# A change to a kernel

A Trainium2 kernel in raw Bass. Each change is traced through the code before it is run; then its result is given, and at the end why.

## The inputs

From the reference program:

~~~python
D_MODEL = 1024
BATCH = 1
SEQ = 256
DEPTH = 1
ATTN_HEADS = 8
HEAD_DIM = 64
ATTN_W = ATTN_HEADS * HEAD_DIM
MOBA_BLOCK = 256
MOBA_TOPK = 3
Q_CHUNK = 64
POOL_GROUPS = 4
POOL_GROUP_W = 128
POOL_W = POOL_GROUPS * POOL_GROUP_W
POOL_WINDOWS = (2, 4, 8, 16)
NUM_BUCKETS = 32
MAX_DISTANCE = 128
D_FF = 2816
CONV_W = 3
EPS = 1e-6
IN_W = 3 * ATTN_W + POOL_W + 2 * D_MODEL
DEPTH_2 = 2
N_MIXERS = 2
A_Q_HEADS = D_MODEL // HEAD_DIM
A_KV_HEADS = A_Q_HEADS // 4
A_GROUP = A_Q_HEADS // A_KV_HEADS
WINDOW = 128
B_HEADS = D_MODEL // HEAD_DIM
BLOCK = 128
REL_BUCKETS = 32
REL_MAX_DIST = 128
FORGET_BIAS_INIT = 2.0
N_A_LAYERS = (DEPTH_2 + 1) // 2
N_B_LAYERS = DEPTH_2 // 2
A_IN = (A_Q_HEADS + 2 * A_KV_HEADS) * HEAD_DIM
B_IN = 3 * B_HEADS * HEAD_DIM + B_HEADS
_drawn_inputs = setup_inputs
def setup_inputs(seed=0):
    out = dict(first_inputs(seed))
    for name, value in second_inputs(seed + 1).items():
        if name != "x":
            out[name + "_2"] = value
    return out
def setup_inputs(seed=0):
    import zlib
    import numpy as np
    out = dict(_drawn_inputs(seed))
    spreads = {}
    factors = {'ada_b': 3.575,
     'norm1_g': 8.0,
     'q_norm_g': 8.0,
     'k_norm_g': 8.0,
     'rel_bias': 8.0,
     'pool_scale': 8.0,
     'w_branch_attn': 6.409,
     'norm2_g': 8.0,
     'conv_b': 8.0,
     'norm_g_2': 7.436,
     'swa_q_g_2': 8.0,
     'swa_k_g_2': 8.0,
     'swa_sink_2': 64.0,
     'fox_b_f_2': 28.769,
     'fox_q_g_2': 8.0,
     'fox_k_g_2': 8.0}
    for name, (base, spread) in spreads.items():
        noise = np.random.default_rng([zlib.crc32(name.encode()), seed]).standard_normal(out[name].shape)
        drawn = base * np.exp(spread * noise) if base else spread * noise
        out[name] = __import__('jax').numpy.asarray(drawn.astype(out[name].dtype))
    for name, factor in factors.items():
        out[name] = (out[name] * factor).astype(out[name].dtype)
    return out
~~~

## The kernel

This version passes the check below. Parts that the changes do not touch are left out, as marked.

~~~python
from contextlib import ExitStack
import numpy as np
import concourse.bass as bass
from concourse import mybir
F32 = mybir.dt.float32
F32R = mybir.dt.float32r
ALU = mybir.AluOpType
ACT = mybir.ActivationFunctionType
P = 128
D = 1024
T = 256
KD = D // P
FF = 2816
HD = 64
UNIT = 2048
CW = 256
NS = 5
FIT = FF // CW
EPS = 1e-6
NEG = -1e30
LOWEST = -3e38
KINDS = ["moba", "conv", "ffn", "swa", "ffn", "ffn", "fox", "ffn"]
NST = len(KINDS)
NUNITS = {"moba": 24, "conv": 3 * FIT, "ffn": 3 * FIT, "swa": 10, "fox": 16}
W0 = [sum(NUNITS[k] for k in KINDS[:s]) for s in range(NST + 1)]
FFN_NO = [sum(k in ("conv", "ffn") for k in KINDS[:s]) for s in range(NST)]
PLAIN_NO = [sum(k == "ffn" for k in KINDS[:s]) for s in range(NST)]
HEADS = {"moba": 8, "swa": 16, "fox": 16}
HEAD0 = [sum(HEADS.get(k, 0) for k in KINDS[:s]) for s in range(NST)]
OUT_UNITS = {"moba": 20, "swa": 6, "fox": 12}
BLOCKS = {"moba": [1, 0, 2], "swa": [2, 0, 1], "fox": [2, 0, 4, 3, 1, 5]}
NORMED = {"moba": [(0, 0), (0, 1), (1, 0), (1, 1)],
          "swa": [(0, 0), (1, 0), (0, 1), (1, 1), (2, 0), (2, 1)],
          "fox": [(0, 0), (1, 0), (0, 1), (1, 1), (3, 0), (3, 1), (4, 0), (4, 1)]}
VALUES = {"moba": [(2, 0), (2, 1)], "swa": [(0, 0), (0, 1)], "fox": [(2, 0), (2, 1), (5, 0), (5, 1)]}
B0 = [sum(len(BLOCKS.get(k, [])) for k in KINDS[:s]) for s in range(NST)]
N0 = [sum(len(NORMED.get(k, [])) for k in KINDS[:s]) for s in range(NST)]
V0 = [sum(len(VALUES.get(k, [])) for k in KINDS[:s]) for s in range(NST)]
SWITCH = 8
ROWS_FROM = {"swa": 12, "fox": 16}
ROWS_STEP = {"swa": 2, "fox": 7}
# ... lines 42 to 50 stand in the diff
PIECES_AT, SUMS_AT, COLS_AT, GATES_AT = {}, {}, {}, {}
for s0, kind0 in enumerate(KINDS):
    w0, n0 = W0[s0], CHUNKS_IN[s0]
    if kind0 in ("conv", "ffn"):
        from0, over = (2, 26) if n0 > 10 else (3, 27)
        turns, at_sums = [], []
        for c0 in range(n0):
            for p0 in range(4 * c0, 4 * c0 + 4):
                u0 = from0 + (p0 * over // (4 * n0) if n0 > 4 else p0)
                if c0 > 2:
                    u0 = max(u0, at_sums[c0 - 3])
                PIECES_AT[w0 + u0] = PIECES_AT.get(w0 + u0, 0) + 1
            u1 = u0 + 2
            if len(at_sums) > 1 and len(turns) < 2 and u1 >= at_sums[-1] + 2:
                turns.append(u1)
                u1 += 2
            if at_sums:
                u1 = max(u1, at_sums[-1] + 2)
            at_sums.append(u1)
            SUMS_AT[w0 + u1] = 1
            COLS_AT[w0 + min(u1 + 1, 32)] = 1
        turns += [at_sums[-1] + 3 + 3 * i0 for i0 in range(2)][len(turns):]
        GATES_AT[w0 + turns[0]], GATES_AT[w0 + turns[1]] = (s0, 0), (s0, 1)
    elif kind0 == "moba":
        for u0 in (2, 3, 4, 4, 5, 5, 6, 7, 8, 9, 10, 11, 12, 12, 13, 14, 14, 15, 16, 16, 17, 17, 18, 18):
            PIECES_AT[w0 + u0] = PIECES_AT.get(w0 + u0, 0) + 1
# ... lines 77 to 82 stand in the diff
K_IDENT, K_HEADS, K_TRI, K_MASK, K_DUP, K_INV, K_END = 0, 128, 256, 384, 640, 896, 960
WINDOWS = (2, 4, 8, 16)
ROWS_LOADED = 23 * 16
SMALL_LOADED = 9 * 16
def chunk_of(c):
    s, i = divmod(c, len(PARTS))
    return (s, *PARTS[i])
def order_of(s, j, part):
    return W0[s] + FFN_ORDER.index((j, part))
def build(nc, a, consts, buckets, out):
    ctx = ExitStack()
    with ctx:
        def sb(name, shape, dt=F32):
            return ctx.enter_context(nc.sbuf_tensor(name, shape, dt))
        def sem(name):
            return ctx.enter_context(nc.semaphore(name))
        hi = sb("hi", [P, NS, UNIT], F32R)
        lo_base = nc.sbuf_base
        lo = sb("lo", [P, NS, UNIT], F32R)
        raw = nc.alloc_sbuf_tensor_at("raw", [P, NS, UNIT], F32, offset=lo_base)
        ada = sb("ada", [P, 2, 2, 512])
        ada_sum = sb("ada_sum", [P, 3, 512])
        x = sb("x", [P, 2, D])
        h_hi = sb("h_hi", [P, KD, T], F32R)
        h_lo = sb("h_lo", [P, KD, T], F32R)
        QT = sb("QT", [P, 8, T])
        KT = sb("KT", [P, 8, T])
        V = sb("V", [P, 2, D])
        o_base = nc.sbuf_base
        o_hi = sb("o_hi", [P, 8, T], F32R)
        pro_sum = nc.alloc_sbuf_tensor_at("pro_sum", [P, 2048], F32, offset=o_base)
        o_lo = sb("o_lo", [P, 8, T], F32R)
        tb_base = nc.sbuf_base
        TB = sb("TB", [P, 16, T])
        f_rows = nc.alloc_sbuf_tensor_at("f_rows", [P, 16, T], F32R, offset=tb_base)
        sq = sb("sq", [P, 4, T])
        std = sb("std", [P, 2, 512])
        hstd = sb("hstd", [P, 2, 8])
# ... lines 121 to 127 left out
        inverses = sb("inverses", [P, 64])
        ones = sb("ones", [P, P])
        f_w = sb("f_w", [P, KD, 16])
        f_hi = sb("f_hi", [P, 2 * KD, 16], F32R)
        f_lo = sb("f_lo", [P, 2 * KD, 16], F32R)
        gate = sb("gate", [P, D])
        c_act = sb("c_act", [P, 16])
        modc = sb("modc", [P, NST, 24])
        acol = sb("acol", [P, NST, 8])
        pro_cols = sb("pro_cols", [P, 2, 2, 4])
        rms = sb("rms", [P, 2, 5])
        eps = sb("eps", [P, 1])
        stat = sb("stat", [P, 3, 8])
        sink = sb("sink", [P, 16])
        warm = sb("warm", [P, 1])
        fb = sb("fb", [16, 1])
        nsink = sb("nsink", [P, 16])
        rel = sb("rel", [64, 24])
        banks = [ctx.enter_context(nc.psum_tensor(f"bank{b}", [P, 512], F32)) for b in range(8)]
        A, G, M, S = banks[0:4], banks[4:6], banks[6], banks[7]
        P_of = [work[:, 384 * n:384 * n + 384] for n in range(3)]
        PT_of = [work[:, 1152 + 384 * n:1536 + 384 * n] for n in range(2)]
        hid_hi = o_hi[:, 0:6, :].rearrange("p (a b) t -> p a b t", a=3)
        hid_lo = o_lo[:, 0:6, :].rearrange("p (a b) t -> p a b t", a=3)
        cv = QT[:, 0:4, :]
        y = QT[:, 4:8, :].rearrange("p (a b) t -> p a (b t)", a=2)
        sil = KT[:, 0:4, :].rearrange("p (a b) t -> p a b t", a=2)
        prod = KT[:, 4:6, :]
        pool_w = KT[:, 4:6, :].rearrange("p a (b c) -> p (a b) c", b=2)
        rows = TB[:, 0:2, :].rearrange("p a (b c) -> p (a b) c", b=2)
        tables = tn[0:33, 0:3, :].rearrange("p a b -> p (a b)")
        table_rows = KT[0:16, 0:3, :].rearrange("p a b -> p (a b)").rearrange("p (a b) -> p a b", a=2)
        c_rows = std[0:16, 0, 0:P]
        hf = tn[:, :, :].rearrange("p a (b c) -> p (a b) c", b=2)
        fz = ada[0:16, :, :, :].rearrange("p a b c -> p (a b c)").rearrange("p (n t) -> p n t", n=8)
        squares = sq[:, :, :].rearrange("p (a b) c -> p a (b c)", a=2)
        flat = lambda ap: ap.rearrange("p a b -> p (a b)")
        pro = [raw[:, n, :] for n in range(1, 5)] + [
# ... lines 166 to 175 stand in the diff
        def xn(t, h):
            return work[:, D * t + 512 * h:D * t + 512 * (h + 1)]
        scratch = nc.dram_tensor("bias_by_distance", (2, 16, 384), F32).ap()
        scratch_f = nc.dram_tensor("forget_rows", (4, 16, T), F32R).ap()
        raw_full = [sem(f"raw_full{n}") for n in range(NS)]
        pro_full = [sem(f"pro_full{n}") for n in range(8)]
        ada_full = [sem(f"ada_full{n}") for n in range(4)]
        rows_full, small_full, x_full = sem("rows_full"), sem("small_full"), sem("x_full")
        c_full, c_turned = sem("c_full"), sem("c_turned")
        rows_clear = sem("rows_clear")
        bias_out, bias_in = sem("bias_out"), sem("bias_in")
        forget_out, stored = sem("forget_out"), sem("stored")
        ones_set, cols_done, c_done = sem("ones_set"), sem("cols_done"), sem("c_done")
        rows_turned = sem("rows_turned")
        bias_sum, bias_rows = sem("bias_sum"), sem("bias_rows")
        f_hi_done, f_lo_done = sem("f_hi_done"), sem("f_lo_done")
        hi_ready, lo_ready, unit_done = sem("hi_ready"), sem("lo_ready"), sem("unit_done")
        pro_step, pro_turned, pro_added = sem("pro_step"), sem("pro_turned"), sem("pro_added")
        ada_step, ada_used, mod_ready, acol_ready = sem("ada_step"), sem("ada_used"), sem("mod_ready"), sem("acol_ready")
        col_added = sem("col_added")
        gate_turned, gate_ready = sem("gate_turned"), sem("gate_ready")
        acc_done, y_ready, x_ready = sem("acc_done"), sem("y_ready"), sem("x_ready")
        ssq_ready, half_ready = sem("ssq_ready"), sem("half_ready")
        std_ready, rstd_ready = sem("std_ready"), sem("rstd_ready")
        xn_ready, xt_done = sem("xn_ready"), sem("xt_done")
        hf_ready, hhi_ready, h_ready = sem("hf_ready"), sem("hhi_ready"), sem("h_ready")
        group_done, group_copied, group_turned = sem("group_done"), sem("group_copied"), sem("group_turned")
        cv_ready, tap_done, conv_done = sem("cv_ready"), sem("tap_done"), sem("conv_done")
        gu_done, silu_ready, mul_done = sem("gu_done"), sem("silu_ready"), sem("mul_done")
        hid_turned = sem("hid_turned")
        csilu_ready, cmul_done = sem("csilu_ready"), sem("cmul_done")
        hid_hi_done, hid_ready = sem("hid_hi_done"), sem("hid_ready")
        v_ready = sem("v_ready")
        p_ready, sig_ready = sem("p_ready"), sem("sig_ready")
        prod_done, bsq_ready, bsum_done = sem("prod_done"), sem("bsq_ready"), sem("bsum_done")
        bstd_ready, brs_ready, bn_ready = sem("bstd_ready"), sem("brs_ready"), sem("bn_ready")
        bt_done, bk_ready = sem("bt_done"), sem("bk_ready")
# ... lines 213 to 218 left out
        ohi_done, olo_done = sem("ohi_done"), sem("olo_done")
        pool_step, pool_ready, pw_done = sem("pool_step"), sem("pool_ready"), sem("pw_done")
# ... lines 221 to 227 left out
        def product_bank(s, b, t):
            if b < 2:
                return A[2 + b] if t else G[b]
            return (G[0], G[1], M)[(2 * (b - 2) + t) % 3] if KINDS[s] == "fox" else G[t]
# ... lines 232 to 237 left out
        def normed_heads(s, b):
            return 4 if KINDS[s] == "swa" and b == 0 else 8
        def normed_to(s, b, t):
            kind = KINDS[s]
            if kind == "moba":
                dst, n, gain = (KT, 0, 1) if b == 0 else (QT, 0, 0)
            elif kind == "swa":
# ... lines 245 to 248 left out
            if kind != "fox" and b:
                dst = dst[:, :, ::-1]
            return dst, C_GAIN + gain
        def loads_to(w):
            two = [W0[s] + u for s in range(NST) if KINDS[s] == "ffn" for u in range(3 * FIT) if FFN_ORDER[u][1] < 2]
            return w // NS + 1 + sum(u <= w and u % NS == w % NS for u in two)
# ... lines 255 to 269 left out
        def unit_source(s, m):
            kind = KINDS[s]
            if kind == "moba":
# ... lines 273 to 283 left out
            w_in, w_out = ((a["swa_w_in_2"][0], a["swa_w_out_2"][0]) if kind == "swa" else
# ... lines 285 to 297 left out
        def _(sp):
            def raw_of(w, tiles):
                return raw[:, w % NS, :].rearrange("p (k n) -> p k n", k=tiles)
            def free_slot(w):
                if w >= NS:
                    sp.wait_ge(unit_done, w - NS + 1)
                elif w:
# ... lines 305 to 308 left out
            def load_up(s, j, part):
                w = order_of(s, j, part)
                up, _ = ffn_weights(s)
# ... lines 312 to 320 left out
            def load_down(s, j):
                _, down = ffn_weights(s)
# ... lines 323 to 330 left out
            for s, kind in enumerate(KINDS):
                if kind in HEADS:
                    for m in range(NUNITS[kind]):
                        load(W0[s] + m, *unit_source(s, m))
                else:
                    for j, part in FFN_ORDER:
                        if part < 2:
                            load_up(s, j, part)
                        else:
                            load_down(s, j)
            for t in range(2):
                for h in range(2):
                    sp.wait_ge(x_ready, 4 * (NST - 1) + 2 * t + h + 1)
                    sp.dma_start(out[0, P * t:P * (t + 1), 512 * h:512 * (h + 1)],
                                 x[:, t, 512 * h:512 * (h + 1)]).then_inc(stored, 16)
            sp.wait_ge(stored, 64)
        @block.gpsimd
        def _(pool):
            pool.dma_start(mask[:, :], consts[:, K_MASK:K_MASK + 2 * P]).then_inc(small_full, 16)
            pool.dma_start(inverses[:, :], consts[:, K_INV:K_END]).then_inc(small_full, 16)
            pool.dma_start(tables, buckets).then_inc(small_full, 16)
            pool.wait_ge(ones_set, 1)
            pool.dma_start(rel[0:32, 0:8], a["rel_bias"]).then_inc(small_full, 16)
            pool.dma_start(rel[0:32, 8:24], a["rel_bias_2"]).then_inc(small_full, 16)
            pool.dma_start(f_w[:, :, :], all_rows(a["fox_w_in_2"][0])[:, :, 3 * D:3 * D + 16]).then_inc(small_full, 16)
            pool.dma_start(pool_w[:, :, :], a["pool_w"][0].rearrange("g c d -> c g d")).then_inc(small_full, 16)
            over_partitions = lambda ap: bass.AP(tensor=ap.tensor, offset=ap.offset, ap=[[0, P], [1, 16]])
            pool.dma_start(sink[:, :], over_partitions(a["swa_sink_2"][0:1, :])).then_inc(small_full, 16)
            pool.dma_start(fb[:, :], a["fox_b_f_2"].rearrange("a h -> h a")).then_inc(small_full, 16)
            def by_distance(n, heads):
                src = bass.AP(tensor=scratch.tensor, offset=scratch.offset + n * 16 * 384,
                              ap=[[1, P], [384, heads], [1, T]])
                pool.dma_start(TB[:, 0:heads, :], src).then_inc(bias_in, 16)
            next_piece = 0
            def load_pieces(stages):
                nonlocal next_piece
                last = PIECES * sum(CHUNKS_IN[:stages])
# ... lines 368 to 378 stand in the diff
                        pool.wait_ge(pv_done, (8, 24, 40)[before - 1])
                        if before == 1:
                            pool.wait_ge(pool_ready, 4)
                    pool.dma_start(piece_of(n), ada_columns(c)[:, 2 * q:2 * q + 2, :]).then_inc(ada_full[slot], 16)
                    next_piece += 1
            def forget_rows():
                pool.wait_ge(am_done, HEAD0[6])
                nc.gpsimd.memset(f_rows[0:68, :, :].bitcast(F32), 1.0).then_inc(rows_ones, 1)
                pool.wait_ge(rows_ones, 1)
                pool.wait_ge(nft_ready, 4)
                pool.dma_start(scratch_f.rearrange("n h t -> h n t"), f_parts[:, :, :]).then_inc(forget_out, 16)
                pool.wait_ge(forget_out, 16)
                for odd in range(2):
                    for n in range(2):
                        pool.dma_start(f_rows[64 * odd + 2 - 2 * n:64 * odd + 4 - 2 * n, 8 - 8 * n:16 - 8 * n, :],
                                       scratch_f[2 * n:2 * n + 2, odd:16:2, :]).then_inc(bias_in, 16)
            pool.wait_ge(bias_rows, 1)
            for n in range(2):
                heads = (8, 16)[n]
                pool.dma_start(scratch[n, 0:heads, :], table_rows[0:heads, n, :]).then_inc(bias_out, 16)
            pool.wait_ge(bias_out, 32)
            pool.wait_ge(cols_done, 2)
            by_distance(0, 8)
            load_pieces(1)
            pool.wait_ge(merged, 4)
            load_pieces(2)
            by_distance(1, 16)
            load_pieces(6)
            forget_rows()
            load_pieces(NST)
        @block.scalar
        def _(act):
            next_hi = 0
            def split_to(w):
                nonlocal next_hi
                while next_hi <= w and next_hi < W0[-1]:
                    n = next_hi
# ... lines 416 to 549 left out
            def block_values(s, v):
# ... lines 551 to 553 left out
                if s and v == 0:
                    act.wait_ge(ada_step, 2 * PIECES * sum(CHUNKS_IN[:s]))
                src, dst = ((product_bank(s, b, t)[:, CW:2 * CW], V[:, t, 0:CW]) if kind == "swa" else
                            (product_bank(s, b, t)[:, :], V[:, t, 512 * (v // 2):512 * (v // 2 + 1)]))
                nc.scalar.activation(dst, src, ACT.Copy).then_inc(v_ready, 1)
            def exps(s, h):
                n = HEAD0[s] + h
# ... lines 561 to 565 left out
                if KINDS[s] == "swa":
                    ins = nc.scalar.activation(st[:, 6:8], st[:, 2:4], ACT.Exp, bias=sink[:, h:h + 1])
                ins.then_inc(exp_done, 1)
            def pt_copy(s, h):
                n = HEAD0[s] + h
# ... lines 571 to 574 left out
                if KINDS[s] != "fox":
# ... lines 576 to 578 left out
            def out_hi(s, pair):
                n = HEAD0[s] // 2 + pair
                act.wait_ge(pv_done, 2 * n + 2)
                nc.scalar.activation(o_hi[:, pair, :], value_bank(2 * pair), ACT.Copy).then_inc(ohi_done, 1)
            def attention_step(s, t):
                nh = HEADS[KINDS[s]]
# ... lines 585 to 603 left out
            for n, name in enumerate(["q_norm_g", "k_norm_g", "swa_q_g_2", "swa_k_g_2", "fox_q_g_2", "fox_k_g_2"]):
# ... lines 605 to 625 left out
            for s, kind in enumerate(KINDS):
# ... lines 627 to 632 left out
                elif kind == "ffn":
                    for j in range(FIT):
                        ffn_step(s, j)
                elif kind == "moba":
# ... lines 637 to 656 left out
                    for t in range(HEADS[kind] + 3):
# ... lines 658 to 679 left out
                elif kind == "swa":
# ... lines 681 to 700 left out
                    for t in range(HEADS[kind] + 3):
# ... lines 702 to 704 left out
                        elif t == 2:
                            block_evict(s, 4)
                            block_square(s, 5)
                        elif t == 3:
                            block_root(s, 5)
                        elif t == 5:
# ... lines 711 to 713 left out
                        elif t == 17:
                            split_through(s, 11)
                    split_through(s, NUNITS[kind] + 1)
                else:
# ... lines 718 to 742 left out
                    for t in range(HEADS[kind] + 3):
# ... lines 744 to 754 left out
                        elif t in (3, 5, 7, 8, 9, 11):
                            split_through(s, 11 + (3, 5, 7, 8, 9, 11).index(t))
                        elif t == 17:
# ... lines 758 to 760 left out
        def _(dve):
# ... lines 762 to 777 left out
            def pieces(count):
                nonlocal next_piece
                for _ in range(count):
                    n = next_piece
                    c, q = PRO_CHUNKS + n // PIECES, n % PIECES
                    slot, count_to = piece_slot(n)
                    dve.wait_ge(ada_full[slot], 16 * count_to)
                    for i in range(2):
                        ada_op(c, 2 * q + i, piece_of(n)[:, i, :])
                    next_piece += 1
            def columns(count):
                nonlocal next_mod
                for _ in range(count):
                    c = next_mod
                    s, part, half = chunk_of(c)
                    n = 8 * part + 4 * half
                    bias = C_ADAB + 24 * s if s < 2 else C_ADAB2[(s - 2) // 3] + 24 * ((s - 2) % 3)
                    dve.wait_ge(ada_used, c + 1 - PRO_CHUNKS)
                    nc.vector.tensor_reduce(modc[:, s, n:n + 4], M[:, :].rearrange("p (a b) -> p a b", b=P),
                                            mybir.AxisListType.X, ALU.add).then_inc(col_added, 1)
                    dve.wait_ge(col_added, c + 1 - PRO_CHUNKS)
                    nc.vector.tensor_tensor(modc[:, s, n:n + 4], modc[:, s, n:n + 4], cols[:, bias + n:bias + n + 4],
                                            ALU.add).then_inc(mod_ready, 1)
                    if part == 1:
                        gain = (C_N1, C_N2)[s] if s < 2 else C_NG2 + 8 * (s - 2)
                        dve.wait_ge(mod_ready, c + 1)
                        nc.vector.scalar_tensor_tensor(acol[:, s, 4 * half:4 * half + 4], in0=modc[:, s, n:n + 4],
                                                       scalar=1.0, in1=cols[:, gain + 4 * half:gain + 4 * half + 4],
                                                       op0=ALU.add, op1=ALU.mult).then_inc(acol_ready, 1)
                    next_mod += 1
            def split_to(w):
                nonlocal next_lo
                while next_lo <= w and next_lo < W0[-1]:
# ... lines 811 to 815 left out
                    pieces(PIECES_AT.get(n, 0))
                    columns(COLS_AT.get(n, 0))
# ... lines 818 to 925 left out
                    src = src.rearrange("p (a b) -> p a b", b=HD).unsqueeze(2).to_broadcast([P, 4, 2, HD])
                    by = by.unsqueeze(2).unsqueeze(3).to_broadcast([P, 4, 2, HD])
                    nc.vector.tensor_tensor(dst.rearrange("p (a c b) -> p a c b", a=4, c=2), src, by,
                                            ALU.mult).then_inc(bn_ready, 1)
            def max_of(s, h):
                kind = KINDS[s]
                n = HEAD0[s] + h
                st, pr, L = stat[:, n % 3, :], P_of[n % 3], logit_bank(h)
                b0, b1 = (mask[:, P:2 * P], mask[:, :]) if kind == "fox" else (TB[:, h, P:2 * P], TB[:, h, :])
                most = nsink[:, h:h + 1] if kind == "swa" else -LOWEST
                dve.wait_ge(qk_done, n + 1)
                if n >= 3:
                    dve.wait_ge(tr_done, n - 2)
                nc.vector.tensor_tensor_reduce(pr[:, 0:P], L[:, 0:P], b0, -1.0, most, ALU.add, ALU.min, st[:, 2:3])
                nc.vector.tensor_tensor_reduce(pr[:, P:384], L[:, P:384], b1, -1.0, most, ALU.add, ALU.min,
                                               st[:, 3:4]).then_inc(am_done, 1)
            def normalise(s, h):
                n = HEAD0[s] + h
                st, pr = stat[:, n % 3, :], P_of[n % 3]
                dve.wait_ge(exp_done, n + 1)
                if KINDS[s] == "swa":
                    nc.vector.tensor_tensor(st[:, 4:6], st[:, 4:6], st[:, 6:8], ALU.add).then_inc(den_ready, 1)
                    dve.wait_ge(den_ready, HEAD0[s] + 2 * h + 1)
                nc.vector.reciprocal(st[:, 4:6], st[:, 4:6]).then_inc(den_ready, 1)
                dve.wait_ge(den_ready, n + 1 + (h + 1 if KINDS[s] == "swa" else 16 if KINDS[s] == "fox" else 0))
                nc.vector.tensor_scalar(pr[:, 0:P], pr[:, 0:P], st[:, 4:5], None, ALU.mult)
                nc.vector.tensor_scalar(pr[:, P:384], pr[:, P:384], st[:, 5:6], None, ALU.mult).then_inc(nm_done, 1)
            def out_lo(s, pair):
                n = HEAD0[s] // 2 + pair
                dve.wait_ge(ohi_done, n + 1)
                nc.vector.tensor_tensor(o_lo[:, pair, :], value_bank(2 * pair), o_hi[:, pair, :].bitcast(F32),
                                        ALU.subtract).then_inc(olo_done, 1)
            def attention_step(s, t):
                kind = KINDS[s]
                nh = HEADS[kind]
                if t < nh:
                    max_of(s, t)
                if 0 <= t - 1 < nh:
# ... lines 964 to 969 stand in the diff
                ins.then_inc(pool_step, 1)
                dve.wait_ge(pool_step, pool_steps)
            def pool_branch(g):
                w = WINDOWS[g]
                if g:
                    dve.wait_ge(pool_ready, g)
                src = V[:, g // 2, 512 + T * (g % 2):512 + T * (g % 2 + 1)]
                have, shift = src, 1
                n = 0
                while shift < w:
                    nxt = sq[:, n % 2, :]
                    nc.vector.tensor_copy(nxt[:, 0:shift], have[:, 0:shift])
                    step(nc.vector.tensor_tensor(nxt[:, shift:T], have[:, shift:T], have[:, 0:T - shift], ALU.add))
                    have, shift, n = nxt, 2 * shift, n + 1
                mean = sq[:, 2, 0:16]
                step(nc.vector.tensor_tensor(mean, have[:, 0:16], inverses[:, 16 * g:16 * (g + 1)], ALU.mult))
                dst = std[:, g // 2, T * (g % 2):T * (g % 2 + 1)]
                nc.vector.tensor_tensor(dst[:, 0:16], mean, src[:, 0:16], ALU.subtract)
                nc.vector.scalar_tensor_tensor(dst[:, 16:T], in0=have[:, 16:T], scalar=1.0 / w, in1=src[:, 16:T],
                                               op0=ALU.mult, op1=ALU.subtract).then_inc(pool_ready, 1)
            def merge(half, splits):
                base = W0[0]
                flat = lambda ap: ap.rearrange("p a b -> p (a b)")
                pair = (2 * half, 2 * half + 1)
                ma = lambda n: work[:, 1024 * (n % 2):1024 * (n % 2) + 512]
                mb = lambda n: work[:, 1024 * (n % 2) + 512:1024 * (n % 2 + 1)]
                dve.wait_ge(unit_done, base + 17 + 2 * half)
                if half:
                    dve.wait_ge(merged, 2)
                for n in pair:
                    nc.vector.tensor_tensor(ma(n), A[n % 2][:, :], flat(TB[:, 8 + 2 * n:10 + 2 * n, :]),
                                            ALU.mult).then_inc(merge_a, 1)
                split_through(0, splits)
                dve.wait_ge(unit_done, base + 18 + 2 * half)
                for n in pair:
                    gate_p = (QT if n < 2 else KT)[:, 4 + 2 * (n % 2):6 + 2 * (n % 2), :]
                    nc.vector.tensor_tensor(mb(n), A[2 + n % 2][:, :], flat(gate_p), ALU.mult).then_inc(merge_b, 1)
                for n in pair:
# ... lines 1008 to 1057 left out
            for s, kind in enumerate(KINDS):
# ... lines 1059 to 1064 left out
                elif kind == "ffn":
                    for j in range(FIT):
                        ffn_step(s, j)
                elif kind == "moba":
# ... lines 1069 to 1078 left out
                    block_norm(s, 2)
                    block_sums(s, 3)
                    block_norm(s, 3)
                    split_through(s, 6)
                    dve.wait_ge(bias_in, 16)
                    for t in range(HEADS[kind] + 3):
                        attention_step(s, t)
                        if t in (0, 2, 4, 6, 8):
                            split_through(s, 7 + t // 2)
                    dve.wait_ge(p_ready, 2)
                    for r in range(8):
                        split_through(s, 10 + r)
                        if r < 4:
                            pool_branch(r)
                        if r == 6:
                            pm = sq[:, :, :].rearrange("p a b -> p (a b)")
                            ph = o_hi[:, 4:8, :].rearrange("p a b -> p (a b)")
                            pl = o_lo[:, 4:8, :].rearrange("p a b -> p (a b)")
                            dve.wait_ge(ps_ready, 4)
                            nc.vector.tensor_copy(ph, pm).then_inc(phi_done, 1)
                            dve.wait_ge(phi_done, 1)
                            nc.vector.tensor_tensor(pl, pm, ph.bitcast(F32), ALU.subtract).then_inc(pool_split, 1)
                    split_through(s, 18)
                    dve.wait_ge(sig_ready, 8)
                    merge(0, 19)
                    split_through(s, 20)
                    merge(1, 21)
                    split_to(W0[s + 1])
                elif kind == "swa":
                    nc.vector.tensor_scalar(nsink[:, :], sink[:, :], -1.0, None, ALU.mult)
                    block_sums(s, 0)
                    block_norm(s, 0)
                    block_sums(s, 1)
                    split_through(s, 4)
                    block_norm(s, 1)
                    block_sums(s, 2)
                    block_norm(s, 2)
# ... lines 1116 to 1121 stand in the diff
                        if t in (0, 3):
                            block_sums(s, 4 + t // 3)
# ... lines 1124 to 1129 stand in the diff
                    block_norm(s, 0)
                    block_sums(s, 1)
                    split_through(s, 4)
                    block_norm(s, 1)
                    block_sums(s, 2)
                    split_through(s, 5)
                    block_norm(s, 2)
                    dve.wait_ge(fl_done, 1)
                    nc.vector.tensor_scalar(fz[:, 0, :], A[0][0:16, 0:T], fb[:, 0:1], None, ALU.add).then_inc(fz_ready, 1)
                    dve.wait_ge(fz_ready, 1)
                    nc.vector.scalar_tensor_tensor(fz[:, 1, :], in0=fz[:, 0, :], scalar=-1.0, in1=fz[:, 0, :],
                                                   op0=ALU.mult, op1=ALU.min).then_inc(fz_ready, 1)
                    dve.wait_ge(f_ln, 1)
                    nc.vector.scalar_tensor_tensor(fz[:, 4, :], in0=fz[:, 0, :], scalar=0.0, in1=fz[:, 3, :],
                                                   op0=ALU.min, op1=ALU.subtract).then_inc(lf_ready, 1)
                    dve.wait_ge(lf_ready, 1)
                    nc.vector.tensor_tensor_scan(fz[:, 5, :], ones[0:16, 0:1].to_broadcast([16, T]), fz[:, 4, :], 0.0,
                                                 ALU.mult, ALU.add).then_inc(cum_done, 1)
                    block_sums(s, 3)
                    block_norm(s, 3)
                    dve.wait_ge(cum_done, 1)
                    nc.vector.tensor_copy(f_parts[:, 0, :], fz[:, 5, :]).then_inc(nft_ready, 1)
                    dve.wait_ge(nft_ready, 1)
                    nc.vector.tensor_tensor(f_parts[:, 1, :], fz[:, 5, :], f_parts[:, 0, :].bitcast(F32),
                                            ALU.subtract).then_inc(nft_ready, 1)
                    nc.vector.tensor_scalar(f_parts[:, 2, :], f_parts[:, 0, :].bitcast(F32), -1.0, None,
                                            ALU.mult).then_inc(nft_ready, 1)
                    dve.wait_ge(nft_ready, 2)
                    nc.vector.tensor_scalar(f_parts[:, 3, :], f_parts[:, 1, :].bitcast(F32), -1.0, None,
                                            ALU.mult).then_inc(nft_ready, 1)
                    split_through(s, 7)
                    for t in range(HEADS[kind] + 3):
                        attention_step(s, t)
                        if 2 <= t < 6:
                            block_sums(s, t + 2)
                            block_norm(s, t + 2)
                        if t in (0, 1, 3, 4, 6, 8, 9, 10, 12):
# ... lines 1167 to 1171 left out
        def _(pe):
# ... lines 1173 to 1182 left out
            def take(w):
                if w in GATES_AT:
                    gate_rows(*GATES_AT[w])
                sums(SUMS_AT.get(w, 0))
# ... lines 1187 to 1196 left out
            def sums(count):
                nonlocal reduced
                for _ in range(count):
                    c = reduced
                    pe.wait_ge(ada_step, 8 * (c + 1 - PRO_CHUNKS))
                    pe.wait_ge(mod_ready, c)
                    if turned:
                        pe.wait_ge(gate_ready, turned)
                    for i in range(4):
                        ins = nc.tensor.transpose(M[:, P * i:P * (i + 1)], ada_sum[:, c % 3, P * i:P * (i + 1)], ident[:, :])
                    ins.then_inc(ada_used, 1)
                    reduced += 1
# ... lines 1209 to 1224 left out
            def rows_times(w, tiles, xh, xl, t, k0, first, last, s):
                wh, wl = unit_of(w, tiles)
                for h in range(2):
                    for k in range(tiles):
                        start, stop = first and k == 0, last and k == tiles - 1
# ... lines 1230 to 1235 left out
                    if last and 2 * t + h < 3:
# ... lines 1237 to 1244 left out
            def last_downs(s):
                last = FIT - 1
                down(s, last - 1, 0)
                down(s, last, 0)
                down(s, last - 2, 1).then_inc(unit_done, 1)
                down(s, last - 1, 1).then_inc(unit_done, 1)
                if s < NST - 1:
                    turn_x(s + 1, 0)
                down(s, last, 1).then_inc(unit_done, 1)
# ... lines 1254 to 1316 left out
            def first_group(s, t):
                for u in range(2):
# ... lines 1319 to 1321 left out
                    elif u == 0:
# ... lines 1323 to 1332 left out
                    elif u:
# ... lines 1334 to 1360 left out
            def block_rows(s, b, t, first, last):
                kind = KINDS[s]
                bank = product_bank(s, b, t)
                for k in range(first, last):
# ... lines 1365 to 1369 left out
                    if k == 0 and b >= 2:
# ... lines 1371 to 1375 left out
                        elif before in NORMED[kind]:
# ... lines 1377 to 1386 left out
                    elif k == KD - 1:
# ... lines 1388 to 1401 left out
            def logits(s, h):
                n = HEAD0[s] + h
                if n >= 2:
                    pe.wait_ge(am_done, n - 1)
                if h == 0 and KINDS[s] == "fox":
# ... lines 1407 to 1409 left out
                if h in (SWITCH, SWITCH + 1) and KINDS[s] == "fox":
# ... lines 1411 to 1413 left out
                k = (KT[row:row + HD, 4 + h // 4, :] if KINDS[s] == "swa" else KT[row:row + HD, h // 2, :])
                if KINDS[s] != "fox":
# ... lines 1416 to 1419 left out
                mm(L[:, 0:P], q[:, 0:P], k[:, 0:P], start=True, stop=False, skip_group_check=True)
                mm(L[:, 0:P], f_q[:, 0:P], f_k[:, 0:P], start=False, stop=True, skip_group_check=True)
                mm(L[:, P:384], q[:, P:T], k, start=False, stop=False, skip_group_check=True)
                mm(L[:, P:384], f_q[:, P:T], f_k, start=False, stop=True, skip_group_check=True).then_inc(qk_done, 1)
            def turn(s, h):
                n = HEAD0[s] + h
                pe.wait_ge(nm_done, n + 1)
                if n:
                    pe.wait_ge(ptc_done, n)
                for c in range(3):
                    ins = nc.tensor.transpose(turn_bank(h)[:, P * c:P * (c + 1)], P_of[n % 3][:, P * c:P * (c + 1)], ident[:, :])
                ins.then_inc(tr_done, 1)
            def values(s, h):
                kind = KINDS[s]
                n = HEAD0[s] + h
                pair = n // 2
                pe.wait_ge(ptc_done, n + 1)
                if h % 2 == 0 and pair >= 1:
                    pe.wait_ge(olo_done, pair)
                if h == 0:
                    pe.wait_ge(v_ready, V0[s] + 2)
                if h == SWITCH:
                    pe.wait_ge(mod_ready, reduced)
                    pe.wait_ge(gate_ready, turned)
                v = h // 4 if kind == "swa" else h
                row = HD * (h % 2)
                Z, pt = value_bank(h), PT_of[n % 2]
                mm(Z[row:row + HD, 0:T], V[:, 0, HD * v:HD * (v + 1)], pt[:, 0:T], start=True, stop=False,
                   skip_group_check=True)
                mm(Z[row:row + HD, P:T], V[:, 1, HD * v:HD * (v + 1)], pt[:, T:384], start=False, stop=True,
                   skip_group_check=True).then_inc(pv_done, 1)
            def attention_step(s, t):
                nh = HEADS[KINDS[s]]
                if t == 0:
                    logits(s, 0)
                if t + 1 < nh:
                    logits(s, t + 1)
                if 0 <= t - 2 < nh:
# ... lines 1458 to 1463 stand in the diff
                    take(w)
                pe.wait_ge(olo_done, HEAD0[s] // 2 + max(2 * o + 2, SWITCH // 2 if t else 0))
                if o == 0:
                    pe.wait_ge(am_done, HEAD0[s] + SWITCH)
                ins = rows_times(w, 2, o_hi, o_lo, t, 2 * o, o == 0, o == 3, s)
                if t:
                    ins.then_inc(unit_done, 1)
            def steps(s, turns):
                kind = KINDS[s]
                for t in range(HEADS[kind] + 3):
                    if t == 0:
                        step_rows(s, 0)
                        pe.wait_ge(bk_ready, N0[s] + 4)
                    attention_step(s, t)
                    if t in turns:
                        turn_block(s, 4 + turns.index(t))
                    if t:
                        step_rows(s, t)
                    if t == 10:
                        step_out(s, 0, 0)
                    elif t == 13:
                        step_out(s, 1, 0)
                    elif t == 14:
# ... lines 1487 to 1493 stand in the diff
                step_out(s, 3, 1)
            def wide_half(i):
                u, n = 6 + i // 2, i % 2
                if n == 0:
                    if u < 8:
                        pe.wait_ge(v_ready, u - 5)
                    elif u < 10:
                        pe.wait_ge(p_ready, u - 7)
                    elif u > 10:
                        pe.wait_ge(sig_ready, u - 10)
                half(u, wide_bank(u), n)
            def out_units(s, xh, xl):
                first = W0[s] + OUT_UNITS[KINDS[s]]
                for o, t in [(0, 0), (0, 1), (1, 0), (2, 0), (3, 0), (1, 1), (2, 1), (3, 1)]:
                    if t == 0:
                        take(first + o)
                        pe.wait_ge(merged, 2 if o < 2 else 4)
                    elif o == 3:
                        turn_x(s + 1, 0)
                    if o == 0:
                        pe.wait_ge((merge_a, merge_b)[t], 4)
                    ins = rows_times(first + o, 2, xh, xl, t, 2 * o, o == 0, o == 3, s)
                    if t:
                        ins.then_inc(unit_done, 1)
            pe.wait_ge(c_full, 48)
            nc.tensor.transpose(S[:, 0:16], c_rows, ident[0:16, 0:16]).then_inc(c_turned, 1)
            turn_x(0, 0)
            turn_x(0, 1)
            pe.wait_ge(rows_full, ROWS_LOADED)
            for t in range(4):
                ins = nc.tensor.transpose(G[0][:, P * t:P * (t + 1)], rows[:, t, :], ident[:, :])
            ins.then_inc(rows_turned, 1)
            pe.wait_ge(ones_set, 1)
            pe.wait_ge(small_full, SMALL_LOADED)
            pe.wait_ge(cols_done, 1)
            for n in range(2):
                heads = (8, 16)[n]
# ... lines 1531 to 1544 left out
            for s, kind in enumerate(KINDS):
# ... lines 1546 to 1548 left out
                elif kind == "conv":
                    conv(s)
                elif kind == "moba":
# ... lines 1552 to 1561 left out
                    for t in range(HEADS[kind] + 3):
# ... lines 1563 to 1566 left out
                    for i in range(HEADS[kind] + 3, 20):
# ... lines 1568 to 1588 left out
                else:
# ... lines 1590 to 1596 left out
                    if kind == "swa":
# ... lines 1598 to 1625 left out
def constants():
# ... lines 1627 to 1634 left out
    for g, w in enumerate(WINDOWS):
        k[:, K_INV + 16 * g:K_INV + 16 * (g + 1)] = 1.0 / np.minimum(np.arange(16) + 1, w)
    return k
def bucket_tables():
    t = np.zeros((33, 2, 384), np.float32)
    for n, window in enumerate((T, P)):
        for x in range(384):
# ... lines 1642 to 1644 left out
            elif d < 16:
# ... lines 1646 to 1662 left out
~~~

## The check

Each version is built for the chip and then run in the instruction-level simulator with its race detector on. The run must end, and the outputs must be finite and agree with the reference within bounds. A version can fail by a data race, a semaphore race, a deadlock, NaN or inf, wrong values, a read of memory that it has not written, or a refusal by the build. The simulator fills memory that was never written with NaN and refuses most reads of bytes that still belong to an earlier tile. The race detector takes semaphore waits and drains, with what follows from them, as order. Queue order serves between TensorE's matmuls and transposes, except in the row-tile case below; on another engine it does not order a compute instruction's write after an earlier compute instruction's read, whatever the distance. It also counts as data races, when nothing orders them, two engines on one PSUM bank and 32-partition quadrant, reads included; two matmuls from different row tiles of one tiling mode into one bank and quadrant; and two Pool instructions in which different Q7 cores both read or both write the same 16 partitions, the cores being counted from each operand's start partition. A wait on an engine's compute instruction covers its earlier compute instructions. Most reads of SBUF or PSUM bytes last written under another tensor's name are refused, padding included.

## Change 1, to the kernel above

~~~diff
--- before.py
+++ after.py
@@ -42,9 +42,10 @@
 PARTS = [(0, 0), (1, 0), (0, 1), (1, 1), (2, 0), (2, 1)]
 PRO_CHUNKS = 4
 PIECES = 4
-CHUNKS_IN = [6, 6, 12, 0, 9, 9, 0, 2]
+CHUNKS_IN = [6, 6, 9, 3, 9, 9, 0, 2]
 ATTENTIONS = [s for s, k in enumerate(KINDS) if k in HEADS]
-RING_FROM = PIECES * CHUNKS_IN[0]
+SLOT_OF = [n % 2 if k in HEADS else n % 4
+           for s, k in enumerate(KINDS) for n in range(PIECES * sum(CHUNKS_IN[:s]), PIECES * sum(CHUNKS_IN[:s + 1]))]
 FFN_ORDER = ([(0, 0), (0, 1), (1, 0), (1, 1), (0, 2)]
              + [u for j in range(2, FIT - 2) for u in ((j, 0), (j, 1), (j - 1, 2))]
              + [(FIT - 2, 0), (FIT - 2, 1), (FIT - 1, 0), (FIT - 1, 1), (FIT - 3, 2), (FIT - 2, 2), (FIT - 1, 2)])
@@ -77,6 +78,12 @@
         SUMS_AT.update({w0 + u: 1 for u in (7, 9, 13, 17, 19, 22)})
         COLS_AT.update({w0 + u: 1 for u in (8, 10, 14, 18, 20, 23)})
         GATES_AT[w0 + 15], GATES_AT[w0 + 21] = (s0, 0), (s0, 1)
+    elif kind0 == "swa":
+        PIECES_AT[w0 + 4] = 2
+PIECES_STEP = {"moba": (), "swa": range(8, 16), "fox": ()}
+SUMS_STEP = {"moba": (), "swa": (1,), "fox": ()}
+COLS_STEP = {"moba": (), "swa": (2,), "fox": ()}
+SUMS_LAST = {"swa": 2, "fox": 0}
 C_ADAB, C_N1, C_N2, C_NG2 = 0, 64, 72, 80
 C_ADAB2, C_CONVB, C_PSCALE, C_GAIN = (128, 256), 200, 244, 248
 C_CONVW = (328, 384, 428)
@@ -166,10 +173,7 @@
             flat(V[:, :, :]), flat(QT[:, :, :]), flat(TB[:, 8:16, :]),
             ada[:, :, :, :].rearrange("p a b c -> p (a b c)")]
         def piece_slot(n):
-            if n < RING_FROM:
-                return n % 2, n // 2 + 1
-            q = n % 4
-            return q, (n - RING_FROM) // 4 + 1 + (RING_FROM // 2 if q < 2 else 0)
+            return SLOT_OF[n], SLOT_OF[:n + 1].count(SLOT_OF[n])
         def piece_of(n):
             q, _ = piece_slot(n)
             return ada[:, q, :, :] if q < 2 else V[:, q - 2, :].rearrange("p (a b) -> p a b", a=2)
@@ -368,11 +372,11 @@
                 while next_piece < last:
                     n = next_piece
                     c, q = PRO_CHUNKS + n // PIECES, n % PIECES
-                    slot, _ = piece_slot(n)
+                    slot, count_to = piece_slot(n)
                     if n < 2:
                         pool.wait_ge(pro_step, KD)
-                    else:
-                        earlier = n - 2 if n < RING_FROM + 4 else n - 4
+                    elif count_to > 1:
+                        earlier = max(m for m in range(n) if SLOT_OF[m] == slot)
                         pool.wait_ge(ada_step, 2 * (earlier + 1))
                     if slot >= 2:
                         before = sum(n >= PIECES * sum(CHUNKS_IN[:s + 1]) for s in ATTENTIONS)
@@ -964,6 +968,8 @@
                     normalise(s, t - 1)
                 if 0 <= t - 3 < nh and (t - 3) % 2:
                     out_lo(s, (t - 3) // 2)
+                columns(int(t in COLS_STEP[kind]))
+                pieces(int(t in PIECES_STEP[kind]))
             def step(ins):
                 nonlocal pool_steps
                 pool_steps += 1
@@ -1116,6 +1122,7 @@
                     split_through(s, 5)
                     block_sums(s, 3)
                     block_norm(s, 3)
+                    pieces(2)
                     dve.wait_ge(bias_in, 32)
                     for t in range(HEADS[kind] + 3):
                         attention_step(s, t)
@@ -1124,6 +1131,7 @@
                             block_norm(s, 4 + t // 3)
                         if t in (1, 2, 4, 6, 8):
                             split_through(s, 6 + t // 2)
+                    columns(2)
                     split_to(W0[s + 1])
                 else:
                     block_sums(s, 0)
@@ -1458,6 +1466,7 @@
                     turn(s, t - 2)
                 if 0 <= t - 3 < nh:
                     values(s, t - 3)
+                sums(int(t in SUMS_STEP[KINDS[s]]))
             def step_out(s, o, t):
                 w = W0[s] + OUT_UNITS[KINDS[s]] + o
                 if t == 0:
@@ -1487,7 +1496,12 @@
                         step_out(s, 0, 1)
                     elif t == 17:
                         step_out(s, 2, 0)
+                last = SUMS_LAST[kind]
+                if last:
+                    pe.wait_ge(olo_done, (HEAD0[s] + HEADS[kind]) // 2)
+                    sums(1)
                 step_out(s, 3, 0)
+                sums(last // 2)
                 step_out(s, 1, 1)
                 step_out(s, 2, 1)
                 turn_x(s + 1, 0)
~~~

### Trace

Step 1. The hunks in order.
- `CHUNKS_IN` moves three chunks from stage 2 (ffn) to stage 3 (swa). `SLOT_OF` replaces `RING_FROM`.
- The swa tables place 2 pieces at unit 4, 8 pieces at steps 8..15, sums at step 1, columns at step 2, and two last sums.
- `piece_slot` is rewritten from `SLOT_OF`; it selects `ada` or `V` and the `ada_full[slot]` count.
- The Pool loader's `ada_step` wait is reworked.
- DVE `attention_step` gains `columns` and `pieces`; swa gains `pieces(2)` before the loop and `columns(2)` after it.
- PE `attention_step` gains `sums`; `steps` gains a wait on `olo_done` and two `sums(1)` around `step_out(s, 3, 0)`. These write bank `M`.

Step 2. Totals. Old 6+6+12+0+9+9+0+2 = 44, new 6+6+9+3+9+9+0+2 = 44, and 4 + 44 = 48 chunks = 8 stages of 6. After stage 2 the finished chunks are 0..24; swa needs 18..23. Stage 4 needs 24..27 for shift and scale, and 25, 26, 27 now come from swa. Pieces for swa are 84..95: 2 at unit 4, 2 before the loop, 8 in steps 8..15, so 12 in all. Sums are 1+1+1 and columns 1+2. The counts balance.

Step 3. Stage 2 timetable with n0 = 9, so `(3, 27)`. Chunk index 0 has pieces at 3,3,4,5 and its sum at 7. Index 1 sums at 10. Index 2 has u1 = 13, takes turn 13 and sums at 15. Index 3 sums at 17; index 4 takes turn 19 and sums at 21; then 23, 25, 28, 31, with columns at 32. Gate chunks 16 and 17 have columns at 8 and 11, ahead of the turns at 13 and 19. All keys lie inside the 33 units, and no sums key is written twice.

Step 4. Slots. n = 0..23 gives n%2, 24..83 n%4, 84..95 n%2, 96..175 n%4. Does the reader's count match the DMA count? Both come from `SLOT_OF[:n + 1].count(SLOT_OF[n])`, and every DMA increments `ada_full[slot]` by 16 in n order. n = 84 is slot 0 with previous user 80, so it waits `ada_step` 162. n = 86 waits for 84. n = 96 waits for 94 (190), and n = 97 for 95. n = 98 is slot 2 with previous user 82 (166). One DMA per semaphore is in flight, so no partial count of a later DMA can meet an earlier wait.

Step 5. First use of slots 2 and 3, n = 26 and 27: `elif count_to > 1` is false, so there is no `ada_step` wait. Is `V` free? `if slot >= 2` still applies: before = 1 since 26 >= 24, so `pv_done` 8 and `pool_ready` 4 are waited for. These cover PE's value reads and the DVE reads of `V` in `pool_branch`. The dropped wait protected no byte of `V`. For n = 98 the second threshold is 4*24 = 96, giving `pv_done` 24, all heads of moba and swa. For n = 170 the third is 4*42 = 168, giving 40. The threshold sums equal the old ones.

Step 6. `V` when swa starts. ACT waits `ada_step` 2*4*21 = 168 before its first value copy, which is the consumption of all pieces 0..83. Pieces 84..95 use slots 0 and 1, in `ada`, so `V` is not touched while swa holds values there. Another view of `ada`, `fz`, belongs to fox, after pieces up to 167; `load_pieces(6)` ends at 168 as before.

Step 7. `ada_sum[:, c % 3]`: chunks 25, 26, 27 use 1, 2, 0. Chunk 27 overwrites 24, whose sum was issued at stage 2 unit 31 and whose column, waiting on `ada_used`, DVE handles in the stage 2 schedule. Chunk 28 overwrites 25, whose column comes at step 2. `ada_op` is left out, but with this order DVE has passed each `ada_used` wait already.

Step 8. Can DVE and PE lock at steps 1 and 2? PE at t = 1 issues `logits(s, 2)`, then `sums(1)` with c = 25: it waits `ada_step` 8*22 = 176. Pieces 84..87 are before the DVE loop, and 88*2 = 176. It also waits `mod_ready` 25, met by chunk 24's columns. DVE at t = 2 runs `max_of(2)`, whose logits stand before the sum, then `normalise(1)`, then waits `ada_used` 22. Nothing PE needs before its sum follows that wait on DVE. Pool's n = 84 precedes any swa condition, since `load_pieces(6)` runs straight on.

Step 9. Bank `M` around the first sum. swa's products use `A`, `G[b]` and `G[t]`, never `M`. Values take a wait at SWITCH: `pe.wait_ge(mod_ready, reduced)` with reduced = 26, at t = 11, behind the t = 2 column. So the DVE read of `M` ends before values(8). `logit_bank`, `turn_bank`, `value_bank` and the bank of `turn_block` are left out. Whether `turn_block` touches `M` in the window t = 1..2 is not visible.

Step 10. Last sums. PE waits `olo_done` (8+16)//2 = 12. DVE's last `out_lo` is at t = 18, t-3 = 15 odd, pair 7, index 4+7 = 11, increment 12. That instruction waits `ohi_done`, so both the ACT and the DVE read of the value bank are over. Then c = 26 waits `ada_step` 184, reached at t = 11, and `mod_ready` 26. DVE's `columns(2)` follows the loop and waits `ada_used` 23. PE then runs `step_out(s, 3, 0)`: unit 9, whose DVE split is due by t = 6 through `split_through(s, 9)`. The second `sums(1)`, c = 27, waits `mod_ready` 27, which DVE gives after the first sum. DVE then waits `ada_used` 24 from it. The exchange alternates without a cycle.

Step 11. Do DVE's columns now wait behind something that PE provides later? Before them stand only loop items ending at `olo_done` 12, and after them `split_to(W0[s + 1])`. The three `step_out` calls after the second sum need `A` banks and o data, ready already. `turn_x(s + 1, 0)` comes after both sums, so the stage 4 normalised rows can wait for `acol` and `modc` without holding PE back from them. The exact waits of that consumer are left out; chunk 27 is the last part-1 chunk of stage 4, so a count of `acol_ready` or `mod_ready` that covers all of stage 4's shift and scale reaches its goal only with it.

Step 12. Legality and names. The new operations are the old transposes into `M` and the old DVE reduce from `M`, one PSUM input. Table keys: PE `attention_step` looks up `SUMS_STEP` for moba, swa and fox, all present. `SUMS_LAST` lacks moba, but the printed moba branch runs its own loop and not `steps`. For fox `sums(0)` does nothing. `columns` and `pieces` are defined earlier in the DVE block, `sums` before `steps` in PE. No bytes are allocated.

Step 13. Weighing. Counts, slots, waits and both exchanges between PE and DVE close on printed lines. The riskiest access is the late write of `M` in `sums(1)` over the value bank, closed by `pe.wait_ge(olo_done, (HEAD0[s] + HEADS[kind]) // 2)`. The earlier one at t = 1 is closed for values by the wait at SWITCH; the hidden bank of the block transposes is the remaining doubt. The forecast is that the version passes.

Verdict before the run: it passes the check (chance of passing: 84 in 100).

### Result

The version passed the check. It also gave the right result on a Trainium2 chip.

## Why change 1 passed

A near version failed with a data race:

~~~text
RaceCondition: Single-core race (core 0)
WRITE(V) without proper synchronization with prior op WRITE(V) that updates ada_full2 to 256, but this WRITE only waited on ada_full2 >= 240. The prior op is SDMA packets on SWDGE queue 0 (qPoolDynamic) engines 0,1,2,3,4,5,6,7,8,9,10,11,12,13,14,15 (#99 on engine 0).
Prior Instruction I-849 :  PL DMACopy wait:S[pool_ready]>=4 out=[dt.float32@V_set:[[2048, 128], [512, 2], [1, 512]]] in=[dt.float32@in_ada_w_2_set+4725760:[[9216, 128], [1179648, 2], [1, 512]]] queue=qPoolDynamic mode=Copy oob_is_err=True cce_op=AluOpType.bypass single_packet=False ant_dge_precooked=False  update:S[ada_full2]+=16
[cut]
~~~

From that version to this one:

~~~diff
--- before.py
+++ after.py
@@ -45,5 +45,6 @@
 CHUNKS_IN = [6, 6, 9, 3, 9, 9, 0, 2]
 ATTENTIONS = [s for s, k in enumerate(KINDS) if k in HEADS]
-RING_FROM = PIECES * CHUNKS_IN[0]
+SLOT_OF = [n % 2 if k in HEADS else n % 4
+           for s, k in enumerate(KINDS) for n in range(PIECES * sum(CHUNKS_IN[:s]), PIECES * sum(CHUNKS_IN[:s + 1]))]
 FFN_ORDER = ([(0, 0), (0, 1), (1, 0), (1, 1), (0, 2)]
              + [u for j in range(2, FIT - 2) for u in ((j, 0), (j, 1), (j - 1, 2))]
@@ -173,8 +174,5 @@
             ada[:, :, :, :].rearrange("p a b c -> p (a b c)")]
         def piece_slot(n):
-            if n < RING_FROM:
-                return n % 2, n // 2 + 1
-            q = n % 4
-            return q, (n - RING_FROM) // 4 + 1 + (RING_FROM // 2 if q < 2 else 0)
+            return SLOT_OF[n], SLOT_OF[:n + 1].count(SLOT_OF[n])
         def piece_of(n):
             q, _ = piece_slot(n)
@@ -375,9 +373,9 @@
                     n = next_piece
                     c, q = PRO_CHUNKS + n // PIECES, n % PIECES
-                    slot, _ = piece_slot(n)
+                    slot, count_to = piece_slot(n)
                     if n < 2:
                         pool.wait_ge(pro_step, KD)
-                    else:
-                        earlier = n - 2 if n < RING_FROM + 4 else n - 4
+                    elif count_to > 1:
+                        earlier = max(m for m in range(n) if SLOT_OF[m] == slot)
                         pool.wait_ge(ada_step, 2 * (earlier + 1))
                     if slot >= 2:
~~~

The easiest break is `V` during swa. ACT copies swa's values into `V` after `ada_step` reaches 2\*4\*21 = 168, which covers pieces 0..83 only. Pieces 84..95 are now swa's own. In slots 2 and 3 they would wait, besides `ada_step` for the ring's earlier piece, only for `pv_done` 8 and `pool_ready` 4, since `before` becomes 2 at n = 96.

`SLOT_OF` closes this: `n % 2 if k in HEADS` puts 84..95 in slots 0 and 1, both in `ada`. The next `V` piece, n = 98, waits for `pv_done` 24.

The near version used `q = n % 4` for every n from 24. Slot 2 then holds 26, 30, and so on. Its 15th piece is 82 (`ada_full2` 240) and its 16th is 86 (256). The message names exactly that pair: the DMA into `V` updates to 256, and the other write had waited only for 240. That other write is likely the value copy in `block_values`; the message as printed does not name it. The rule comes from the code and the message: a wait on piece 83's work does not order piece 86's DMA.

`piece_slot` now counts from `SLOT_OF`. The loader takes the true previous user, so n = 86 waits for 84 and n = 98 for 82. The old formula would not match the new slots.

The trace in hindsight. Step 6, with step 4's slots, decided it: swa's pieces stay in `ada` while `V` holds values. Step 13 ranks the late write of `M` as riskiest, while the near run shows `V` was the place that broke.

Steps 9, 10 and 13 rest on left-out definitions of `value_bank` and `turn_block`. Step 7 rests on the unseen `ada_op`, and step 11 on the consumer's hidden waits. The simulator pass shows no race or deadlock on `M`, `ada_sum` or those waits in this version. The chip run gave the right result as well.

To carry over. When work that loads through a ring is moved into a stage that uses some of the ring's slots for its own data, check which slot each moved piece takes and whether the stage's wait on that ring still covers it.
